# A change to a kernel

A Trainium2 kernel in Tile. Each change is traced through the code before it is run; then its result is given, and at the end why.

## The inputs

From the reference program:

~~~python
D_MODEL = 1024
BATCH = 1
SEQ = 512
DEPTH = 2
GRID_W = 64
CTX_LEN = 256
D_MIX = D_MODEL
POOL_WINDOWS = (2, 4, 8, 16)
D_POOL = D_MIX // 4
POOL_GROUP = D_POOL // len(POOL_WINDOWS)
SWA_HEADS = 4
SWA_KV_HEADS = 2
SWA_HEAD_DIM = 64
SWA_WINDOW = 128
BLOCK = 128
MLA_HEADS = 4
MLA_NOPE = 64
MLA_ROPE = 32
MLA_V = 64
MLA_Q_RANK = 256
MLA_KV_RANK = 128
SGU_HEADS = 4
SGU_WIDTH = D_MIX // 4
SGU_HEAD_DIM = SGU_WIDTH // SGU_HEADS
SGU_CHUNK = 128
D_FF = 4 * D_MODEL
ROPE_BASE = 10000.0
DN_ALPHA = (2 * DEPTH) ** 0.25
DN_BETA = (8 * DEPTH) ** -0.25
N_MOD = 6
EPS = 1e-6
W_POOL = D_POOL
W_SWA_Q = SWA_HEADS * SWA_HEAD_DIM
W_MLA_CQ = MLA_Q_RANK
W_SGU = 2 * SGU_WIDTH
W_SWA_KV = SWA_KV_HEADS * SWA_HEAD_DIM
W_MLA_CKV = MLA_KV_RANK
W_MLA_KR = MLA_ROPE
C_POOL = 0
C_SWA_Q = C_POOL + W_POOL
C_MLA_CQ = C_SWA_Q + W_SWA_Q
C_SGU = C_MLA_CQ + W_MLA_CQ
C_KV = C_SGU + W_SGU
C_SWA_K = C_KV
C_SWA_V = C_SWA_K + W_SWA_KV
C_MLA_CKV = C_SWA_V + W_SWA_KV
F32 = jnp.float32
def setup_inputs(seed: int = 0) -> dict:
    key = jax.random.key(seed)
    ks = jax.random.split(key, 32)
    L, D = DEPTH, D_MODEL
    def nrm(i, shape, s):
        return jax.random.normal(ks[i], shape, F32) * s
    gate_offset = jnp.repeat(jnp.array([0., 0., 1., 0., 0., 1.], F32), D)
    return {
        'x': nrm(0, (BATCH, SEQ, D), 1.0),
        'c': nrm(1, (BATCH, D), 1.0),
        'ctx': nrm(2, (BATCH, CTX_LEN, D), 1.0),
        'c_ctx': nrm(3, (D,), 1.0),
        'w_ada': nrm(4, (L, D, N_MOD * D), 0.25 * D ** -0.5),
        'b_ada': nrm(5, (L, N_MOD * D), 0.02) + gate_offset,
        'w_in': nrm(6, (L, D, D_IN), D ** -0.5),
        'pool_w': nrm(7, (L, len(POOL_WINDOWS), POOL_GROUP, POOL_GROUP), POOL_GROUP ** -0.5),
        'pool_scale': 1.0 + nrm(8, (L, D_POOL), 0.1),
        'swa_sink': nrm(9, (L, SWA_HEADS), 0.5),
        'mla_q_norm': 1.0 + nrm(10, (L, MLA_Q_RANK), 0.02),
        'mla_w_uq': nrm(11, (L, MLA_Q_RANK, MLA_HEADS * (MLA_NOPE + MLA_ROPE)), MLA_Q_RANK ** -0.5),
        'mla_kv_norm': 1.0 + nrm(12, (L, MLA_KV_RANK), 0.02),
        'mla_w_ukv': nrm(13, (L, MLA_KV_RANK, MLA_HEADS * (MLA_NOPE + MLA_V)), MLA_KV_RANK ** -0.5),
        'sgu_norm_g': 1.0 + nrm(14, (L, SGU_WIDTH), 0.02),
        'sgu_norm_b': nrm(15, (L, SGU_WIDTH), 0.02),
        'sgu_w': nrm(16, (L, SGU_HEADS, SGU_CHUNK, SGU_CHUNK), SGU_CHUNK ** -0.5),
        'sgu_b': 1.0 + nrm(17, (L, SGU_HEADS, SGU_CHUNK), 0.02),
        'w_out': nrm(18, (L, D_MIX, D), D_MIX ** -0.5 * DN_BETA),
        'ln1_g': 1.0 + nrm(19, (L, D), 0.02),
        'ln1_b': nrm(20, (L, D), 0.02),
        'w_ff1': nrm(21, (L, D, D_FF), D ** -0.5),
        'w_ff2': nrm(22, (L, D_FF, D), D_FF ** -0.5 * DN_BETA),
        'ln2_g': 1.0 + nrm(23, (L, D), 0.02),
        'ln2_b': nrm(24, (L, D), 0.02),
    }
def setup_inputs(seed=0):
    import zlib
    import numpy as np
    out = dict(_drawn_inputs(seed))
    spreads = {}
    factors = {'ctx': 3.365,
     'swa_sink': 35.816,
     'mla_q_norm': 8.0,
     'mla_kv_norm': 8.0,
     'sgu_norm_g': 8.0,
     'sgu_norm_b': 8.0,
     'sgu_b': 8.0}
    for name, (base, spread) in spreads.items():
        noise = np.random.default_rng([zlib.crc32(name.encode()), seed]).standard_normal(out[name].shape)
        drawn = base * np.exp(spread * noise) if base else spread * noise
        out[name] = __import__('jax').numpy.asarray(drawn.astype(out[name].dtype))
    for name, factor in factors.items():
        out[name] = (out[name] * factor).astype(out[name].dtype)
    return out
~~~

## The kernel

This version passes the check below. Parts that the changes do not touch are left out, as marked.

~~~python
import math
from contextlib import ExitStack
import numpy as np
import concourse.bass as bass
import concourse.tile as tile
from concourse import mybir
from concourse.masks import make_identity
F32 = mybir.dt.float32
F32R = mybir.dt.float32r
AF = mybir.ActivationFunctionType
ALU = mybir.AluOpType
AX = mybir.AxisListType
PSUM = bass.MemoryType.PSUM
DRAM = bass.MemoryType.DRAM
D = 1024
NL = 512
NC = 256
LT = NL // 128
CT = NC // 128
KT = D // 128
DEPTH = 2
DFF = 4096
EPS = 1e-6
ALPHA = (2 * DEPTH) ** 0.25
NEG = -1.0e30
SWA_SHUF = [i ^ 16 for i in range(32)]
MLA_SHUF = [i ^ 8 for i in range(32)]
N_RAW = 4
N_W = 8
N_Z = 18
N_T = 6
def _noSync():
    return mybir.DependencyInfo(mybir.DependencyClass.NoSync, mybir.DependencyReason.DATA)
class Trunk:
    def __init__(self, tc, ctx, A, out, dbg=None, stop=None):
        self.tc = tc
        self.nc = tc.nc
        self.A = A
# ... lines 39 to 42 left out
        self.pc = e(tc.tile_pool(name="pc", bufs=1))
        self.px = e(tc.tile_pool(name="px", bufs=6))
        self.pg = e(tc.tile_pool(name="pg", bufs=4))
        self.ph = e(tc.tile_pool(name="ph", bufs=16))
        self.pr = e(tc.tile_pool(name="pr", bufs=N_RAW))
        self.pw = e(tc.tile_pool(name="pw", bufs=N_W))
        self.pz = e(tc.tile_pool(name="pz", bufs=N_Z))
        self.pt = e(tc.tile_pool(name="pt", bufs=N_T))
        self.ps = e(tc.tile_pool(name="ps", bufs=4))
        self.pd = e(tc.tile_pool(name="pd", bufs=1, space=DRAM))
        self.pa = e(tc.tile_pool(name="pa", bufs=3, space=PSUM))
        self.pf = e(tc.tile_pool(name="pf", bufs=1, space=PSUM))
        self.p2 = e(tc.tile_pool(name="p2", bufs=2, space=PSUM))
    def nm(self, s):
        self.n += 1
        return f"{s}_{self.n}"
    def const(self, shape, dt, name):
        return self.pc.tile(shape, dt, name=name, tag=name)
    def X(self, shape, name):
        return self.px.tile(shape, F32, name=self.nm(name), tag="X")
    def G(self, shape, name):
        return self.pg.tile(shape, F32, name=self.nm(name), tag="G")
    def HL(self, name, dt=F32R):
        return self.ph.tile([128, NL], dt, name=self.nm(name), tag="HL")
    def HC(self, name, dt=F32R):
        return self.ph.tile([128, NC], dt, name=self.nm(name), tag="HC")
    def Z(self, name, dt=F32R):
        return self.pz.tile([128, NL + NC], dt, name=self.nm(name), tag="Z")
    def T(self, name, w=NL):
        return self.pt.tile([128, w], F32, name=self.nm(name), tag="T")
    def S1(self, name, w=1):
        return self.ps.tile([128, w], F32, name=self.nm(name), tag=name)
    def PA(self, name):
        return self.pa.tile([128, 512], F32, name=self.nm(name), tag="A")
    def PF(self, name):
        return self.pf.tile([128, 512], F32, name=self.nm(name), tag="F")
    def P2(self, name):
        return self.p2.tile([128, 1024], F32, name=self.nm(name), tag="S")
    def after(self, inst, prev):
        self.tc.add_manual_dep(inst.ins, prev.ins.name, _noSync(), reason="order")
    def mm(self, out, lhsT, rhs, start, stop):
        return self.nc.tensor.matmul(out, lhsT, rhs, start=start, stop=stop)
    def mm3(self, out, a, b, start, stop):
        i = self.mm(out, a[0], b[0], start, False)
        self.mm(out, a[0], b[1], False, False)
        self.last_mm = self.mm(out, a[1], b[0], False, stop)
        return i
    def split(self, hi, lo, src, scale=None):
        nc = self.nc
        if scale is None:
            nc.scalar.activation(out=hi, in_=src, func=AF.Copy)
            nc.vector.tensor_tensor(out=lo, in0=src, in1=hi.bitcast(F32), op=ALU.subtract)
        else:
            nc.scalar.activation(out=hi, in_=src, func=AF.Copy, scale=scale)
            nc.vector.scalar_tensor_tensor(
                out=lo, in0=src, scalar=scale, in1=hi.bitcast(F32), op0=ALU.mult, op1=ALU.subtract
            )
    def load_w(self, pieces, shape, name, gate=None):
        nc = self.nc
        raw = self.pr.tile(shape, F32, name=self.nm("raw" + name), tag="raw")
        for sl, src in pieces:
            nc.sync.dma_start(out=raw[sl], in_=src)
        hi = self.pw.tile(shape, F32R, name=self.nm("hi" + name), tag="W")
        lo = self.pw.tile(shape, F32R, name=self.nm("lo" + name), tag="W")
        i = nc.scalar.activation(out=hi, in_=raw, func=AF.Copy)
        if gate is not None:
            self.after(i, gate)
        nc.vector.tensor_tensor(out=lo, in0=raw, in1=hi.bitcast(F32), op=ALU.subtract)
        return hi, lo
    def rstd(self, out, var, scale=1.0):
        nc = self.nc
        v = self.S1("rv")
        nc.vector.tensor_scalar(out=v, in0=var, scalar1=scale, scalar2=EPS, op0=ALU.mult, op1=ALU.add)
        nc.gpsimd.tensor_tensor(out=out, in0=v, in1=self.mhalf, op=ALU.pow)
    def stats(self, src, chunks):
        nc = self.nc
        st = self.S1("bst", 6 * chunks)
        for i in range(chunks):
            nc.vector.bn_stats(out=st[:, 6 * i:6 * i + 6], in_=src(i))
        mv = self.S1("bmv", 2)
        nc.vector.bn_aggr(out=mv, in_=st)
        rs = self.S1("brs")
        self.rstd(rs, mv[:, 1:2])
        return mv[:, 0:1], rs
    def tr(self, out, in_, ident=None):
        return self.nc.tensor.transpose(out, in_, self.ident if ident is None else ident)
    def dump(self, name, ap):
        if name in self.dbg:
            self.nc.sync.dma_start(out=self.dbg[name], in_=ap)
    def setup(self):
        nc, A = self.nc, self.A
# ... lines 134 to 154 left out
    def setup_late(self):
        nc, A = self.nc, self.A
        self.identR = self.const([128, 128], F32R, "identR")
        nc.vector.tensor_copy(out=self.identR, in_=self.ident)
        mk = self.T("mk", 384)
        nc.sync.dma_start(out=mk, in_=A["mask"])
        self.mask = self.const([128, 384], F32R, "maskR")
        nc.vector.tensor_copy(out=self.mask, in_=mk)
    def ada(self, l, g, parts=((0, 1, 2, 3),), gates=None):
        nc, A = self.nc, self.A
        w = A["w_ada"][l].rearrange("(p k) n -> p k n", k=8)
        bsrc = A["b_ada"][l, 2048 * g:2048 * g + 2048].rearrange("(q j x) -> j q x", q=4, j=4)
        a = self.pc.tile([128, 4, 128], F32, name=self.nm("adaA"), tag="adaA", bufs=2)
        for part in parts:
            ps = self.PF("ada")
            for i, q in enumerate(part):
                c0 = 2048 * g + 512 * q
                for u in range(4):
                    wt = self.pr.tile([128, 2, 512], F32, name=self.nm("wada"), tag="raw")
# ... lines 174 to 186 left out
            bt = self.pr.tile([128, 4, 128], F32, name=self.nm("badab"), tag="raw")
# ... lines 188 to 199 left out
    def ada_cols(self, a, name, plus_one, parts=((0, 1, 2, 3),)):
        nc = self.nc
        mc = self.pc.tile([128, 16, 2], F32, name=self.nm(name), tag=name, bufs=2)
# ... lines 203 to 212 left out
    def gate_rows(self, a, half, streams):
        res = []
        for s in range(streams):
            d = self.pd.tile([1024], F32, name=self.nm("grow"), tag=self.nm("grow"))
            self.nc.sync.dma_start(
                out=d.rearrange("(q j x) -> j q x", q=2, j=4),
                in_=a[16 * s:16 * s + 97:32, 2 * half:2 * half + 2, :],
            )
            res.append(d)
        return res
    def ln_xn(self, x, dst, act=False):
        nc = self.nc
        m, rs = self.stats(lambda i: x[:, 512 * i:512 * i + 512], 2)
        if act:
            nb = self.S1("nmr")
            nc.vector.scalar_tensor_tensor(
                out=nb, in0=m, scalar=-1.0, in1=rs, op0=ALU.mult, op1=ALU.mult
            )
        for lo, hi, d in dst:
            if act:
                nc.scalar.activation(out=d, in_=x[:, lo:hi], func=AF.Identity, scale=rs, bias=nb)
            else:
                nc.vector.tensor_scalar(
                    out=d, in0=x[:, lo:hi], scalar1=m, scalar2=rs, op0=ALU.subtract, op1=ALU.mult
                )
    def affine_ln(self, x, g, b):
        nc = self.nc
        m, rs = self.stats(lambda i: x[:, 512 * i:512 * i + 512], 2)
        nc.vector.scalar_tensor_tensor(out=x, in0=x, scalar=m, in1=g, op0=ALU.subtract, op1=ALU.mult)
        nc.vector.scalar_tensor_tensor(out=x, in0=x, scalar=rs, in1=b, op0=ALU.mult, op1=ALU.add)
    def modT(self, xn, t0, t1, shift, scale, h, kts=range(KT)):
        nc = self.nc
        n = 128 * (t1 - t0)
        for kt in kts:
            pt = self.PA("hT")
            last = None
            for i in reversed(range(t0, t1)):
                j = self.tr(pt[:, 128 * (i - t0):128 * (i - t0) + 128], xn(i, kt))
                if last is not None:
                    self.after(j, last)
                last = j
            hi, lo = (t[:, 128 * t0:128 * t1] for t in h[kt])
            sc, sh = scale(kt), shift(kt)
            full = self.T("hfull")
            nc.scalar.activation(out=hi, in_=pt[:, :n], func=AF.Identity, scale=sc, bias=sh)
            nc.scalar.activation(out=full[:, :n], in_=pt[:, :n], func=AF.Identity, scale=sc, bias=sh)
            nc.vector.tensor_tensor(out=lo, in0=full[:, :n], in1=hi.bitcast(F32), op=ALU.subtract)
    def params(self, l):
        nc, A = self.nc, self.A
        dq = nc.scalar.dma_start
        P = {}
        def t(shape, name):
            return self.pc.tile(shape, F32, name=self.nm(name), tag=name)
        P["gq"] = t([128, 2], "gq")
        dq(out=P["gq"], in_=A["mla_q_norm"][l].rearrange("(k p) -> p k", p=128))
        nc.vector.tensor_scalar(
            out=P["gq"], in0=P["gq"], scalar1=96.0 ** -0.5, scalar2=None, op0=ALU.mult
        )
        P["gkv"] = t([128, 1], "gkv")
        dq(out=P["gkv"], in_=A["mla_kv_norm"][l].rearrange("(p o) -> p o", o=1))
        P["psc"] = t([128, 2], "psc")
        dq(out=P["psc"], in_=A["pool_scale"][l].rearrange("(k p) -> p k", p=128))
        P["sink"] = t([128, 4], "sink")
        dq(out=P["sink"], in_=A["swa_sink"][l].partition_broadcast(128))
        P["sgb"] = t([128, 2, 256], "sgb")
        dq(out=P["sgb"][:, 0, :], in_=A["sgu_norm_g"][l].partition_broadcast(128))
        dq(out=P["sgb"][:, 1, :], in_=A["sgu_norm_b"][l].partition_broadcast(128))
        P["bs"] = t([128, 2, 128], "bs")
        for h in range(4):
            r = 64 * (h % 2)
            dq(out=P["bs"][r:r + 64, h // 2, :], in_=A["sgu_b"][l, h].partition_broadcast(64))
        P["pw"] = t([128, 2, 128], "pw")
        nc.vector.memset(P["pw"], 0.0)
        for g in range(4):
            r = 64 * (g % 2)
            dq(out=P["pw"][r:r + 64, g // 2, r:r + 64], in_=A["pool_w"][l, g])
        P["swa_t"] = self.G([128, 2, 512], "swat")
        dq(out=P["swa_t"], in_=A["rope"][0])
        P["mla_t"] = self.G([128, 2, 512], "mlat")
        dq(out=P["mla_t"], in_=A["rope"][1])
        return P
    def rope(self, x, p0, p1, tab, shuf):
        nc = self.nc
        sh = self.T("rsh")
        nc.vector.stream_shuffle(sh[p0:p1, :NL], x[p0:p1, :NL], shuf)
        nc.vector.tensor_tensor(out=sh[p0:p1, :NL], in0=sh[p0:p1, :NL], in1=tab[p0:p1, 1, :], op=ALU.mult)
        nc.vector.tensor_tensor(out=x[p0:p1, :NL], in0=x[p0:p1, :NL], in1=tab[p0:p1, 0, :], op=ALU.mult)
        nc.vector.tensor_tensor(out=x[p0:p1, :NL], in0=x[p0:p1, :NL], in1=sh[p0:p1, :NL], op=ALU.add)
    def proj_T(self, l, hL, hC, c0, nf, evict, ctx_too, name):
        A = self.A
        w = A["w_in"][l].rearrange("(k p) n -> p k n", p=128)
        ku = 8 // nf
        big = self.P2(name)
# ... lines 306 to 310 left out
        for u in range(nf):
            W = self.load_w(
                [((slice(None),), w[:, ku * u:ku * u + ku, c0:c0 + 128 * nf])], [128, ku, 128 * nf], name
            )
            for f in range(nf):
                st = [[W[i][:, k, 128 * f:128 * f + 128] for i in range(2)] for k in range(ku)]
                for k in range(ku):
                    kt = ku * u + k
                    self.mm3(pl[f], st[k], hL[kt], kt == 0, kt == 7)
                if ctx_too:
                    for k in range(ku):
                        kt = ku * u + k
                        self.mm3(pc[f], st[k], hC[kt], kt == 0, kt == 7)
        for f in range(nf):
            evict(f, pl[f], pc[f] if ctx_too else None)
    def proj_tok(self, l, tiles, cols, ku, evict, name):
        A = self.A
        w = A["w_in"][l].rearrange("(k p) n -> p k n", p=128)
        n = sum(b - a for a, b in cols)
        outs = []
        for i in range(0, LT, 2):
            t = self.P2(name)
            outs += [t[:, 512 * j:512 * j + n] for j in range(2)]
        outs += [self.PA(name)[:, :n] for _ in range(len(tiles) - LT)]
        k0 = 0
        while k0 < 8:
            kn = min(ku, 8 - k0)
            pieces, o = [], 0
            for a, b in cols:
                pieces.append(((slice(None), slice(None), slice(o, o + b - a)), w[:, k0:k0 + kn, a:b]))
                o += b - a
            W = self.load_w(pieces, [128, kn, n], name)
            for (h, i), ps in zip(tiles, outs):
                for k in range(kn):
                    kt = k0 + k
                    s = [h[kt][j][:, 128 * i:128 * i + 128] for j in range(2)]
                    self.mm3(ps, s, [W[j][:, k, :] for j in range(2)], kt == 0, kt == 7)
            k0 += kn
        for j, ps in enumerate(outs):
            evict(j, ps)
    def softmax(self, S, lo, hi, keep):
        nc = self.nc
        nm = self.S1("nmax")
        nc.vector.tensor_reduce(out=nm, in_=S[:, lo:hi], axis=AX.X, op=ALU.max, negate=True)
        self.np = getattr(self, "np", 0) + 1
        if self.np % 3:
            p = self.pw.tile([128, 1024], F32, name=self.nm("p"), tag="W")
        else:
            p = self.G([128, 1024], "p")
        den = self.S1("den")
        self.last_exp = nc.scalar.activation(
            out=p[:, :hi - lo], in_=S[:, lo:hi], func=AF.Exp, bias=nm, accum_out=den
        )
        rec = self.S1("rec")
        nc.vector.reciprocal(out=rec, in_=den)
        nc.gpsimd.tensor_scalar(
            out=p[:, :keep], in0=p[:, :keep], scalar1=rec, scalar2=1.0, op0=ALU.mult, op1=ALU.mult
        )
        return p
# ... lines 370 to 384 left out
    def pv(self, O, pTs, vs, q0):
        nb = len(vs[0])
        for b in range(nb):
            for j in range(2):
                self.last_pv = self.mm(
                    O[64 * j:64 * j + 64, q0:q0 + 128], vs[j][b], pTs[j][:, 128 * b:128 * b + 128],
                    b == 0, b == nb - 1,
                )
    def mixers(self, l, P, hL, hC):
        nc, A = self.nc, self.A
        full = l == 0
        self.qk = []
        tl = [(hL, i) for i in range(LT)]
        tcx = [(hC, i) for i in range(CT)]
        yL, yC = [None] * KT, [None] * KT
        CQ = [self.X([128, 4, 256], "cqL"), self.X([128, 2, 256], "cqC") if full else None]
        VG = [self.G([128, 4, 256], "vgL"), self.G([128, 2, 256], "vgC") if full else None]
        junk = self.const_junk()
        def ev_b(j, ps):
            s, i = (0, j) if j < LT else (1, j - LT)
            ss, rs = self.S1("ssq"), self.S1("rsq")
            nc.scalar.activation(out=junk, in_=ps[:, 0:256], func=AF.Square, accum_out=ss)
# ... lines 407 to 409 left out
            nc.vector.tensor_scalar(
                out=CQ[s][:, i, :], in0=ps[:, 0:256], scalar1=rs, scalar2=None, op0=ALU.mult
            )
            m, r = self.stats(lambda _: v, 1)
            nc.vector.tensor_scalar(out=v, in0=v, scalar1=m, scalar2=r, op0=ALU.subtract, op1=ALU.mult)
            nc.gpsimd.tensor_tensor(out=v, in0=v, in1=P["sgb"][:, 0, :], op=ALU.mult)
            nc.gpsimd.tensor_tensor(out=v, in0=v, in1=P["sgb"][:, 1, :], op=ALU.add)
        self.proj_tok(l, tl + (tcx if full else []), [(512, 768), (1024, 1280)], 2, ev_b, "wb")
        U = [self.Z("u", F32) for _ in range(2)]
        def ev_u(f, pl, pc):
            nc.scalar.activation(out=U[f][:, :NL], in_=pl, func=AF.Gelu)
            if full:
                nc.scalar.activation(out=U[f][:, NL:], in_=pc, func=AF.Gelu)
        self.proj_T(l, hL, hC, 768, 2, ev_u, full, "wu")
        V = self.X([128, 6, 128], "v")
        CKV = self.X([128, 6, 160], "ckv")
        def ev_a(j, ps):
            nc.scalar.activation(out=V[:, j, :], in_=ps[:, 0:128], func=AF.Copy)
            ss, rs = self.S1("ssk"), self.S1("rsk")
            nc.scalar.activation(out=junk[:, :128], in_=ps[:, 128:256], func=AF.Square, accum_out=ss)
            self.rstd(rs, ss, 1.0 / 128)
            nc.vector.tensor_copy(out=CKV[:, j, 128:160], in_=ps[:, 256:288])
            nc.vector.tensor_scalar(
                out=CKV[:, j, 0:128], in0=ps[:, 128:256], scalar1=rs, scalar2=None, op0=ALU.mult
            )
        self.proj_tok(l, tl + tcx, [(1408, 1696)], 3, ev_a, "wa")
        KH = [self.Z("kh") for _ in range(2)]
        KL = [self.Z("kl") for _ in range(2)]
        def k_split(src, g, a, b):
            r = 64 * g
            o = 64 - r
            nc.scalar.activation(out=KH[g][r:r + 64, a:b], in_=src[r:r + 64], func=AF.Copy)
            nc.scalar.activation(out=KH[g][o:o + 64, a:b], in_=src[r:r + 64], func=AF.Copy)
            for d in (r, o):
                nc.vector.tensor_tensor(
                    out=KL[g][d:d + 64, a:b], in0=src[r:r + 64],
                    in1=KH[g][r:r + 64, a:b].bitcast(F32), op=ALU.subtract,
                )
        def ev_k(f, pl, pc):
            kf = self.T("kf")
            nc.scalar.activation(out=kf, in_=pl, func=AF.Copy)
            self.rope(kf, 0, 128, P["swa_t"], SWA_SHUF)
            for g in range(2):
                k_split(kf, g, 0, NL)
                k_split(pc, g, NL, NL + NC)
        self.proj_T(l, hL, hC, 1280, 1, ev_k, True, "wk")
        QS = [self.Z("qs") for _ in range(4)]
        def q_split(src, h, a, b, scale):
            r = 64 * (h % 2)
            o = 64 - r
            hi = QS[h][r:r + 64, a:b]
            nc.scalar.activation(out=hi, in_=src[r:r + 64], func=AF.Copy, scale=scale)
            nc.vector.scalar_tensor_tensor(
                out=QS[h][o:o + 64, a:b], in0=src[r:r + 64], scalar=scale, in1=hi.bitcast(F32),
                op0=ALU.mult, op1=ALU.subtract,
            )
        def ev_q(f, pl, pc):
            qf = self.T("qf")
            nc.scalar.activation(out=qf, in_=pl, func=AF.Copy)
            self.rope(qf, 0, 128, P["swa_t"], SWA_SHUF)
            for j in range(2):
                q_split(qf, 2 * f + j, 0, NL, 0.125)
                if full:
                    q_split(pc, 2 * f + j, NL, NL + NC, 0.125)
# ... lines 474 to 500 left out
        Wk = self.load_w([((slice(None),), A["mla_w_ukv"][l])], [128, 512], "ukv")
        VM = [self.X([128, 4, 256], "vmL"), self.X([128, 2, 256], "vmC")]
# ... lines 503 to 512 left out
        def mla_q(h, gate):
            QH, QL = self.Z("qh"), self.Z("ql")
# ... lines 515 to 536 left out
        def mla_k(h):
            Kh, Kl = self.Z("mkh"), self.Z("mkl")
            for a, b in ((0, NL), (NL, NL + NC)):
                pk = self.PA("uk")
                self.mm3(
                    pk[0:64, :b - a], [Wk[j][:, 128 * h:128 * h + 64] for j in range(2)],
                    [ckT[j][:, a:b] for j in range(2)], True, True,
                )
                self.split(Kh[0:64, a:b], Kl[0:64, a:b], pk[0:64, :b - a])
            self.split(Kh[64:96, :], Kl[64:96, :], krf[64:96, :])
            return Kh, Kl
        def mla_prep(hs, gate):
            q = [mla_q(h, gate) for h in hs]
            return list(zip(q, [mla_k(h) for h in hs]))
        first_qk = [None]
        def out_pair(O, n, ft, stream):
            if stream == 0:
                hi, lo = self.HL("yh"), self.HL("yl")
                yL[ft] = (hi, lo)
            else:
                hi, lo = self.HC("yh"), self.HC("yl")
                yC[ft] = (hi, lo)
            self.split(hi, lo, O[:, :n])
        def swa_pair(g):
            sc = P["sink"]
            O = self.PA("oswa")
            for i in range(LT):
# ... lines 564 to 568 left out
                for j in range(2):
                    h = 2 * g + j
                    S = self.P2("s")
# ... lines 572 to 586 left out
            if full:
                O = self.PA("oswc")
                for i in range(CT):
                    pTs = []
                    for j in range(2):
                        h = 2 * g + j
                        S = self.P2("sc")
# ... lines 594 to 602 left out
        def mla_pair(pr, QK):
            O = self.PA("omla")
            for i in range(LT):
                pTs, vs = [], []
                for j in range(2):
                    h = 2 * pr + j
                    (q, k) = QK[j]
                    S = self.P2("sm")
# ... lines 611 to 623 left out
            if full:
                O = self.PA("omlc")
                for i in range(CT):
                    pTs, vs = [], []
                    for j in range(2):
                        h = 2 * pr + j
                        (q, k) = QK[j]
                        S = self.P2("smc")
# ... lines 632 to 650 left out
    def const_junk(self):
        if not hasattr(self, "_junk"):
            self._junk = self.const([128, 256], mybir.dt.bfloat16, "junk")
        return self._junk
    def pool(self, l, P, hL, hC, yL, yC, full):
        nc, A = self.nc, self.A
        eng = nc.gpsimd
        jobs = []
        def ev(f, pl, pc):
            for stream, ps, n, c0 in ((0, pl, NL, 0), (1, pc, NC, NL)):
                if ps is None:
                    continue
                xp = self.pt.tile([128, NL + 16], F32, name=self.nm("xp"), tag="T")
# ... lines 664 to 670 left out
                a = self.pt.tile([128, NL + 16], F32, name=self.nm("pa"), tag="T")
                b = self.pt.tile([128, NL + 16], F32, name=self.nm("pb"), tag="T")
# ... lines 673 to 689 left out
        def finish():
            for f, stream, n, d in jobs:
                pp = self.PA("pl")
                self.mm(pp[:, :n], P["pw"][:, f, :], d, True, True)
                if stream == 0:
                    y = (self.HL("yh"), self.HL("yl"))
                    yL[f] = y
                else:
                    y = (self.HC("yh"), self.HC("yl"))
                    yC[f] = y
                self.split(y[0], y[1], pp[:, :n], P["psc"][:, f:f + 1])
        return finish
    def sgu(self, l, P, U, VG, yL, yC, full):
        nc, A = self.nc, self.A
        ws = self.T("ws")
# ... lines 705 to 707 left out
        pt = self.PA("wsT")
# ... lines 709 to 712 left out
        for stream, nt in ((0, LT), (1, CT)) if full else ((0, LT),):
            n = 128 * nt
            for f in range(2):
# ... lines 716 to 737 left out
                self.split(y[0], y[1], t[:, :n])
    def out_proj(self, l, yL, yC, x, xc, gl, gc, gate_inst):
        nc, A = self.nc, self.A
        w = A["w_out"][l].rearrange("(k p) n -> p k n", p=128)
        order = [6, 0, 2, 4]
        for n in range(2):
            Ws = [
                self.load_w([((slice(None),), w[:, k:k + 2, 512 * n:512 * n + 512])], [128, 2, 512], "wo",
                            self.last_exp if n == 0 else None)
                for k in order
            ]
            tiles = [(yL, i, x[i], gl) for i in range(LT)]
            if xc is not None:
                tiles += [(yC, i, xc[i], gc) for i in range(CT)]
            for y, i, xt, g in tiles:
                ps = self.PA("wo")
                first = None
                for u, k0 in enumerate(order):
                    for k in range(2):
                        s = [y[k0 + k][j][:, 128 * i:128 * i + 128] for j in range(2)]
                        f = self.mm3(ps, s, [Ws[u][j][:, k, :] for j in range(2)], u == 0 and k == 0,
                                     u == 3 and k == 1)
                        first = first or f
                if n == 0:
                    self.after(first, gate_inst)
                t = self.T("wot")
                sl = slice(512 * n, 512 * n + 512)
                nc.vector.tensor_tensor(out=t, in0=ps, in1=g[:, sl], op=ALU.mult)
                nc.gpsimd.tensor_tensor(out=xt[:, sl], in0=xt[:, sl], in1=t, op=ALU.add)
    def ffn(self, l, hL, hC, x, xc, gl, gc, done):
        nc, A = self.nc, self.A
        w1 = A["w_ff1"][l].rearrange("(k p) n -> p k n", p=128)
        w2 = A["w_ff2"][l].rearrange("(f p) n -> p f n", p=128)
        NCH = DFF // 512
        full = hC is not None
        def ff1(c):
            fs = []
            for f in range(4 * c, 4 * c + 4):
                W = self.load_w([((slice(None),), w1[:, :, 128 * f:128 * f + 128])], [128, 8, 128], "w1")
                ps = self.P2("ff1")
                Wk = [[W[j][:, k, :] for j in range(2)] for k in range(KT)]
                r = self.T("relu", 768)
                n = NL + NC if full else NL
                if c == 0:
                    parts = [(ps[:, 0:256], hL, 0), (ps[:, 512:768], hL, 256)]
                    views = [(r[:, :NL].rearrange("p (b x) -> p b x", b=2),
                              ps.rearrange("p (b x) -> p b x", b=2)[:, :, 0:256])]
                    if full:
                        pc = self.PA("ff1c")[:, :NC]
                        parts.append((pc, hC, 0))
                        views.append((r[:, NL:n], pc))
                else:
                    parts = [(ps[:, :NL], hL, 0)] + ([(ps[:, NL:n], hC, 0)] if full else [])
                    views = [(r[:, :n], ps[:, :n])]
                for o, h, t0 in parts:
                    t1 = t0 + o.shape[-1]
                    for k in range(KT):
                        self.mm3(o, Wk[k], [t[:, t0:t1] for t in h[k]], k == 0, k == 7)
                for o, i in views:
                    nc.scalar.activation(out=o, in_=i, func=AF.Relu)
                hi, lo = self.Z("fh"), self.Z("fl")
                nc.scalar.activation(out=hi[:, :n], in_=r[:, :n], func=AF.Square)
                nc.vector.tensor_tensor(out=r[:, :n], in0=r[:, :n], in1=r[:, :n], op=ALU.mult)
                nc.vector.tensor_tensor(
                    out=lo[:, :n], in0=r[:, :n], in1=hi[:, :n].bitcast(F32), op=ALU.subtract
                )
                fs.append((hi, lo))
            return fs
        tiles = [(128 * i, x[i], gl) for i in range(LT)]
        if full:
            tiles += [(NL + 128 * i, xc[i], gc) for i in range(CT)]
        def ff2_w(c, n):
            return [
                self.load_w(
                    [((slice(None),), w2[:, 4 * c + 2 * u:4 * c + 2 * u + 2, 512 * n:512 * n + 512])],
                    [128, 2, 512], "w2",
                )
                for u in range(2)
            ]
        def ff2_tile(fs, Ws, n, tile_, last):
            t0, xt, g = tile_
            sl = slice(512 * n, 512 * n + 512)
            ps = self.PA("ff2")
            for u in range(2):
                for k in range(2):
                    s = [fs[2 * u + k][j][:, t0:t0 + 128] for j in range(2)]
                    self.mm3(ps, s, [Ws[u][j][:, k, :] for j in range(2)], u == 0 and k == 0,
                             u == 1 and k == 1)
            t = self.T("fft")
            nc.vector.tensor_tensor(out=t, in0=ps, in1=g[:, sl], op=ALU.mult)
            eng = nc.gpsimd if last else nc.vector
            eng.tensor_tensor(out=xt[:, sl], in0=xt[:, sl], in1=t, op=ALU.add)
        def ff2(c, fs):
            if c < NCH - 1:
                for n in range(2):
                    Ws = ff2_w(c, n)
                    for tl in tiles:
                        ff2_tile(fs, Ws, n, tl, False)
            else:
                Ws = [ff2_w(c, n) for n in range(2)]
                for j, tl in enumerate(tiles):
                    for n in range(2):
                        ff2_tile(fs, Ws[n], n, tl, True)
                    done(j)
        cur = ff1(0)
        for c in range(NCH):
            nxt = ff1(c + 1) if c + 1 < NCH else None
            ff2(c, cur)
            cur = nxt
    def bcast_rows(self, src, name):
        t = self.G([128, 1024], name)
        i = self.nc.scalar.dma_start(out=t, in_=src.partition_broadcast(128))
        self.tc.keep_in_program_order(i)
        return t
    def run(self):
        nc, A = self.nc, self.A
        self.setup()
        x = [self.X([128, 1024], "x") for _ in range(LT)]
        xc = [self.X([128, 1024], "xc") for _ in range(CT)]
# ... lines 857 to 860 left out
        mc = [self.ada_cols(a, "mc0", (1,), halves), None, None]
        for i in range(CT):
            nc.sync.dma_start(out=xc[i], in_=A["ctx"][0, 128 * i:128 * i + 128, :])
        xs = self.pd.tile([NL, D], F32, name="xs")
        for t in x + xc:
            self.ln_xn(t, [(0, 1024, t)])
        def col(m, b, s):
            return lambda kt: m[:, b + kt, s:s + 1]
        def hl():
            return [(self.HL("hh"), self.HL("hl")) for _ in range(KT)]
        def hc():
            return [(self.HC("hh"), self.HC("hl")) for _ in range(KT)]
        hL, hC = hl(), hc()
        for kts in (range(0, 4), range(4, 8)):
            self.modT(lambda i, kt: x[i][:, 128 * kt:128 * kt + 128], 0, LT, col(mc[0], 0, 0),
                      col(mc[0], 8, 0), hL, kts)
        self.modT(lambda i, kt: xc[i][:, 128 * kt:128 * kt + 128], 0, CT, col(mc[0], 0, 1),
                  col(mc[0], 8, 1), hC)
        self.setup_late()
        for l in range(DEPTH):
            last = l == DEPTH - 1
            P = self.params(l)
            yL, yC = self.mixers(l, P, hL, hC)
            gate_inst = self.last_pv
            ns = 1 if last else 2
            nu = 32 if last else 48
            gates = [self.qk[i * len(self.qk) // nu] for i in range(nu)]
            a1 = self.ada(l, 1, gates=gates)
            mc[1] = self.ada_cols(a1, "mc1", ())
            gr1 = self.gate_rows(a1, 0, ns)
            a2 = self.ada(l, 2, gates=gates)
# ... lines 892 to 906 left out
            for t in x + (xc or []):
                nc.gpsimd.tensor_scalar(out=t, in0=t, scalar1=ALPHA, scalar2=1.0, op0=ALU.mult, op1=ALU.mult)
            gl = self.bcast_rows(gr1[0], "gate")
            gc = None if last else self.bcast_rows(gr1[1], "gate")
            g1, b1 = self.bcast_rows(A["ln1_g"][l], "ln1g"), self.bcast_rows(A["ln1_b"][l], "ln1b")
            self.out_proj(l, yL, yC, x, xc, gl, gc, gate_inst)
            def norm1(t):
                self.affine_ln(t, g1, b1)
                a, b = self.T("xn"), self.T("xn")
                self.ln_xn(t, [(0, 512, a), (512, 1024, b)], True)
                nc.gpsimd.tensor_scalar(out=t, in0=t, scalar1=ALPHA, scalar2=1.0, op0=ALU.mult, op1=ALU.mult)
                return a, b
            hL, hC = hl(), None
            for t0 in (0, 2):
                xn = {i: norm1(x[i]) for i in range(t0, t0 + 2)}
                self.modT(lambda i, kt: xn[i][kt // 4][:, 128 * (kt % 4):128 * (kt % 4) + 128], t0, t0 + 2,
                          col(mc[1], 8, 0), col(mc[2], 0, 0), hL)
            if not last:
                hC = hc()
                xn = {i: norm1(xc[i]) for i in range(CT)}
                self.modT(lambda i, kt: xn[i][kt // 4][:, 128 * (kt % 4):128 * (kt % 4) + 128], 0, CT,
                          col(mc[1], 8, 1), col(mc[2], 0, 1), hC)
            gl = self.bcast_rows(gr2[0], "gate")
            gc = None if last else self.bcast_rows(gr2[1], "gate")
            g2, b2 = self.bcast_rows(A["ln2_g"][l], "ln2g"), self.bcast_rows(A["ln2_b"][l], "ln2b")
            hLn, hCn = (None, None) if last else (hl(), hc())
            def done(j):
                t = x[j] if j < LT else xc[j - LT]
                self.affine_ln(t, g2, b2)
                if last:
                    nc.sync.dma_start(out=self.out[128 * j:128 * j + 128, :], in_=t)
                    return
                if j < LT:
                    nc.sync.dma_start(out=xs[128 * j:128 * j + 128, :], in_=t)
                self.ln_xn(t, [(0, 1024, t)], True)
                if j in (1, 3):
                    self.modT(lambda i, kt: x[i][:, 128 * kt:128 * kt + 128], j - 1, j + 1, col(mc0, 0, 0),
                              col(mc0, 8, 0), hLn)
                if j == LT + CT - 1:
                    self.modT(lambda i, kt: xc[i][:, 128 * kt:128 * kt + 128], 0, CT, col(mc0, 0, 1),
                              col(mc0, 8, 1), hCn)
            self.ffn(l, hL, hC, x, xc, gl, gc, done)
            hL, hC = hLn, hCn
def _rope_tables():
    t = np.arange(NL)
    row = (t // 64).astype(np.float32)
    col = (t % 64).astype(np.float32)
    out = np.zeros((2, 128, 2, NL), np.float32)
    for k, d_rot in ((0, 64), (1, 32)):
        d_ax = d_rot // 2
        half = d_ax // 2
        inv = (np.float32(10000.0) ** (-np.arange(0, d_ax, 2, dtype=np.float32) / np.float32(d_ax))).astype(np.float32)
        for p in range(128):
            d = p % d_rot
            pos = row if d < d_ax else col
            e = d % d_ax
            ang = (pos * inv[e % half]).astype(np.float32).astype(np.float64)
            out[k, p, 0] = np.cos(ang)
            out[k, p, 1] = np.sin(ang) * (-1.0 if e < half else 1.0)
    return out
def _mask():
    i = np.arange(128)[:, None]
    j = np.arange(128)[None, :]
    m = np.zeros((128, 384), np.float32)
    m[:, 0:128] = np.where(j >= i, 0.0, NEG)
    m[:, 256:384] = np.where(j <= i, 0.0, NEG)
    return m
def _rcnt():
    out = np.zeros((2, 128, NL + NC), np.float32)
    for f in range(2):
        for g in range(2):
            w = (2, 4, 8, 16)[2 * f + g]
            for n, c0 in ((NL, 0), (NC, NL)):
                t = np.arange(n)
                cnt = np.clip(t + w // 2, 0, n) - np.clip(t - w // 2, 0, n)
                out[f, 64 * g:64 * g + 64, c0:c0 + n] = (1.0 / cnt.astype(np.float32))[None]
    return out
_INS = ['x', 'c', 'ctx', 'c_ctx', 'w_ada', 'b_ada', 'w_in', 'pool_w', 'pool_scale', 'swa_sink',
        'mla_q_norm', 'mla_w_uq', 'mla_kv_norm', 'mla_w_ukv', 'sgu_norm_g', 'sgu_norm_b',
        'sgu_w', 'sgu_b', 'w_out', 'ln1_g', 'ln1_b', 'w_ff1', 'w_ff2', 'ln2_g', 'ln2_b']
def kernel(**inputs):
# ... lines 988 to 990 left out
    arrays, A = {}, {}
# ... lines 992 to 995 left out
    for name, a in data.items():
        arrays[f"in_{name}"] = a
        A[name] = nc.dram_tensor(f"in_{name}", a.shape, mybir.dt.from_np(a.dtype), kind="ExternalInput").ap()
    out = nc.dram_tensor("out_0", (NL, D), F32, kind="ExternalOutput").ap()
# ... lines 1000 to 1005 left out
~~~

## The check

Each version is built for the chip and then run in the instruction-level simulator with its race detector on. The run must end, and the outputs must be finite and agree with the reference within bounds. A version can fail by a data race, a semaphore race, a deadlock, NaN or inf, wrong values, a read of memory that it has not written, or a refusal by the build. The simulator fills memory that was never written with NaN and refuses most reads of bytes that still belong to an earlier tile. Tile gives a tile its slot at its first write; tiles of one tag take their slots in the order in which the code first writes them, while other ready work may be reordered; a deadlock over slots is found when the kernel is built.

## Change 1, to the kernel above

~~~diff
--- before.py
+++ after.py
@@ -323,31 +323,33 @@
                         self.mm3(pc[f], st[k], hC[kt], kt == 0, kt == 7)
         for f in range(nf):
             evict(f, pl[f], pc[f] if ctx_too else None)
-    def proj_tok(self, l, tiles, cols, ku, evict, name):
+    def proj_tok(self, l, groups, cols, ku, evict, name):
         A = self.A
         w = A["w_in"][l].rearrange("(k p) n -> p k n", p=128)
         n = sum(b - a for a, b in cols)
-        outs = []
-        for i in range(0, LT, 2):
-            t = self.P2(name)
-            outs += [t[:, 512 * j:512 * j + n] for j in range(2)]
-        outs += [self.PA(name)[:, :n] for _ in range(len(tiles) - LT)]
-        k0 = 0
-        while k0 < 8:
-            kn = min(ku, 8 - k0)
+        Ws = []
+        for k0 in range(0, KT, ku):
+            kn = min(ku, KT - k0)
             pieces, o = [], 0
             for a, b in cols:
                 pieces.append(((slice(None), slice(None), slice(o, o + b - a)), w[:, k0:k0 + kn, a:b]))
                 o += b - a
             W = self.load_w(pieces, [128, kn, n], name)
-            for (h, i), ps in zip(tiles, outs):
-                for k in range(kn):
-                    kt = k0 + k
-                    s = [h[kt][j][:, 128 * i:128 * i + 128] for j in range(2)]
-                    self.mm3(ps, s, [W[j][:, k, :] for j in range(2)], kt == 0, kt == 7)
-            k0 += kn
-        for j, ps in enumerate(outs):
-            evict(j, ps)
+            Ws += [[W[j][:, k, :] for j in range(2)] for k in range(kn)]
+        for prep, tiles in groups:
+            if prep is not None:
+                prep()
+            big = self.P2(name) if len(tiles) > 1 else None
+            outs = []
+            for x, (h, i, j) in enumerate(tiles):
+                ps = (big[:, 512 * x:512 * x + n] if len(tiles) > 1 else self.PA(name)[:, :n])
+                outs.append(ps)
+            for kt in range(KT):
+                for (h, i, j), ps in zip(tiles, outs):
+                    s = [t[:, 128 * i:128 * i + 128] for t in h[kt]]
+                    self.mm3(ps, s, Ws[kt], kt == 0, kt == KT - 1)
+            for (h, i, j), ps in zip(tiles, outs):
+                evict(j, ps)
     def softmax(self, S, lo, hi, keep):
         nc = self.nc
         nm = self.S1("nmax")
@@ -390,12 +392,11 @@
                     O[64 * j:64 * j + 64, q0:q0 + 128], vs[j][b], pTs[j][:, 128 * b:128 * b + 128],
                     b == 0, b == nb - 1,
                 )
-    def mixers(self, l, P, hL, hC):
+    def mixers(self, l, P, hL, hC, preps):
         nc, A = self.nc, self.A
         full = l == 0
         self.qk = []
-        tl = [(hL, i) for i in range(LT)]
-        tcx = [(hC, i) for i in range(CT)]
+        gr = [[(hL, 0, 0), (hL, 1, 1)], [(hL, 2, 2), (hL, 3, 3)], [(hC, 0, 4), (hC, 1, 5)]]
         yL, yC = [None] * KT, [None] * KT
         CQ = [self.X([128, 4, 256], "cqL"), self.X([128, 2, 256], "cqC") if full else None]
         VG = [self.G([128, 4, 256], "vgL"), self.G([128, 2, 256], "vgC") if full else None]
@@ -414,7 +415,10 @@
             nc.vector.tensor_scalar(out=v, in0=v, scalar1=m, scalar2=r, op0=ALU.subtract, op1=ALU.mult)
             nc.gpsimd.tensor_tensor(out=v, in0=v, in1=P["sgb"][:, 0, :], op=ALU.mult)
             nc.gpsimd.tensor_tensor(out=v, in0=v, in1=P["sgb"][:, 1, :], op=ALU.add)
-        self.proj_tok(l, tl + (tcx if full else []), [(512, 768), (1024, 1280)], 2, ev_b, "wb")
+        gb = list(zip(preps, gr))
+        self.proj_tok(l, gb if full else gb[:2], [(512, 768), (1024, 1280)], 2, ev_b, "wb")
+        if not full:
+            preps[2]()
         U = [self.Z("u", F32) for _ in range(2)]
         def ev_u(f, pl, pc):
             nc.scalar.activation(out=U[f][:, :NL], in_=pl, func=AF.Gelu)
@@ -432,7 +436,7 @@
             nc.vector.tensor_scalar(
                 out=CKV[:, j, 0:128], in0=ps[:, 128:256], scalar1=rs, scalar2=None, op0=ALU.mult
             )
-        self.proj_tok(l, tl + tcx, [(1408, 1696)], 3, ev_a, "wa")
+        self.proj_tok(l, [(None, g) for g in gr], [(1408, 1696)], 3, ev_a, "wa")
         KH = [self.Z("kh") for _ in range(2)]
         KL = [self.Z("kl") for _ in range(2)]
         def k_split(src, g, a, b):
@@ -764,44 +768,65 @@
                 sl = slice(512 * n, 512 * n + 512)
                 nc.vector.tensor_tensor(out=t, in0=ps, in1=g[:, sl], op=ALU.mult)
                 nc.gpsimd.tensor_tensor(out=xt[:, sl], in0=xt[:, sl], in1=t, op=ALU.add)
-    def ffn(self, l, hL, hC, x, xc, gl, gc, done):
+    def ffn(self, l, hL, hC, x, xc, gl, gc, mod2, done):
         nc, A = self.nc, self.A
         w1 = A["w_ff1"][l].rearrange("(k p) n -> p k n", p=128)
         w2 = A["w_ff2"][l].rearrange("(f p) n -> p f n", p=128)
         NCH = DFF // 512
         full = hC is not None
+        def ff1_w(f):
+            W = self.load_w([((slice(None),), w1[:, :, 128 * f:128 * f + 128])], [128, 8, 128], "w1")
+            return [[W[j][:, k, :] for j in range(2)] for k in range(KT)]
+        def ff1_mm(o, h, t0, W):
+            t1 = t0 + o.shape[-1]
+            for k in range(KT):
+                self.mm3(o, W[k], [t[:, t0:t1] for t in h[k]], k == 0, k == KT - 1)
+        def ff1_out(views):
+            r = self.T("relu", 768)
+            n = max(b for (a, b), _ in views)
+            for (a, b), i in views:
+                o = r[:, a:b]
+                if len(i.shape) == 3:
+                    o = o.rearrange("p (b x) -> p b x", b=2)
+                nc.scalar.activation(out=o, in_=i, func=AF.Relu)
+            hi, lo = self.Z("fh"), self.Z("fl")
+            nc.scalar.activation(out=hi[:, :n], in_=r[:, :n], func=AF.Square)
+            nc.vector.tensor_tensor(out=r[:, :n], in0=r[:, :n], in1=r[:, :n], op=ALU.mult)
+            nc.vector.tensor_tensor(out=lo[:, :n], in0=r[:, :n], in1=hi[:, :n].bitcast(F32), op=ALU.subtract)
+            return hi, lo
         def ff1(c):
             fs = []
             for f in range(4 * c, 4 * c + 4):
-                W = self.load_w([((slice(None),), w1[:, :, 128 * f:128 * f + 128])], [128, 8, 128], "w1")
+                W = ff1_w(f)
                 ps = self.P2("ff1")
-                Wk = [[W[j][:, k, :] for j in range(2)] for k in range(KT)]
-                r = self.T("relu", 768)
+                ff1_mm(ps[:, :NL], hL, 0, W)
+                if full:
+                    ff1_mm(ps[:, NL:NL + NC], hC, 0, W)
                 n = NL + NC if full else NL
-                if c == 0:
-                    parts = [(ps[:, 0:256], hL, 0), (ps[:, 512:768], hL, 256)]
-                    views = [(r[:, :NL].rearrange("p (b x) -> p b x", b=2),
-                              ps.rearrange("p (b x) -> p b x", b=2)[:, :, 0:256])]
-                    if full:
-                        pc = self.PA("ff1c")[:, :NC]
-                        parts.append((pc, hC, 0))
-                        views.append((r[:, NL:n], pc))
-                else:
-                    parts = [(ps[:, :NL], hL, 0)] + ([(ps[:, NL:n], hC, 0)] if full else [])
-                    views = [(r[:, :n], ps[:, :n])]
-                for o, h, t0 in parts:
-                    t1 = t0 + o.shape[-1]
-                    for k in range(KT):
-                        self.mm3(o, Wk[k], [t[:, t0:t1] for t in h[k]], k == 0, k == 7)
-                for o, i in views:
-                    nc.scalar.activation(out=o, in_=i, func=AF.Relu)
-                hi, lo = self.Z("fh"), self.Z("fl")
-                nc.scalar.activation(out=hi[:, :n], in_=r[:, :n], func=AF.Square)
-                nc.vector.tensor_tensor(out=r[:, :n], in0=r[:, :n], in1=r[:, :n], op=ALU.mult)
-                nc.vector.tensor_tensor(
-                    out=lo[:, :n], in0=r[:, :n], in1=hi[:, :n].bitcast(F32), op=ALU.subtract
-                )
-                fs.append((hi, lo))
+                fs.append(ff1_out([((0, n), ps[:, :n])]))
+            return fs
+        def ff1_first():
+            fs = []
+            mod2(0, 2, 0)
+            Ws = [ff1_w(f) for f in range(2)]
+            pss = [self.P2("ff1") for _ in range(2)]
+            for f in range(2):
+                ff1_mm(pss[f][:, 0:256], hL, 0, Ws[f])
+            mod2(2, 4, 0)
+            for f in range(4):
+                if f >= 2:
+                    Ws.append(ff1_w(f))
+                    pss.append(self.P2("ff1"))
+                    ff1_mm(pss[f][:, 0:256], hL, 0, Ws[f])
+                ff1_mm(pss[f][:, 512:768], hL, 256, Ws[f])
+                views = [((0, NL), pss[f].rearrange("p (b x) -> p b x", b=2)[:, :, 0:256])]
+                if full:
+                    if f == 0:
+                        mod2(0, CT, 1)
+                    pc = self.PA("ff1c")[:, :NC]
+                    ff1_mm(pc, hC, 0, Ws[f])
+                    views.append(((NL, NL + NC), pc))
+                fs.append(ff1_out(views))
             return fs
         tiles = [(128 * i, x[i], gl) for i in range(LT)]
         if full:
@@ -839,7 +864,7 @@
                     for n in range(2):
                         ff2_tile(fs, Ws[n], n, tl, True)
                     done(j)
-        cur = ff1(0)
+        cur = ff1_first()
         for c in range(NCH):
             nxt = ff1(c + 1) if c + 1 < NCH else None
             ff2(c, cur)
@@ -877,10 +902,11 @@
         self.modT(lambda i, kt: xc[i][:, 128 * kt:128 * kt + 128], 0, CT, col(mc[0], 0, 1),
                   col(mc[0], 8, 1), hC)
         self.setup_late()
+        preps = [None] * 3
         for l in range(DEPTH):
             last = l == DEPTH - 1
             P = self.params(l)
-            yL, yC = self.mixers(l, P, hL, hC)
+            yL, yC = self.mixers(l, P, hL, hC, preps)
             gate_inst = self.last_pv
             ns = 1 if last else 2
             nu = 32 if last else 48
@@ -912,20 +938,16 @@
             self.out_proj(l, yL, yC, x, xc, gl, gc, gate_inst)
             def norm1(t):
                 self.affine_ln(t, g1, b1)
-                a, b = self.T("xn"), self.T("xn")
-                self.ln_xn(t, [(0, 512, a), (512, 1024, b)], True)
+                a, b = self.Z("xn", F32), self.Z("xn", F32)
+                self.ln_xn(t, [(0, 512, a[:, :512]), (512, 1024, b[:, :512])], True)
                 nc.gpsimd.tensor_scalar(out=t, in0=t, scalar1=ALPHA, scalar2=1.0, op0=ALU.mult, op1=ALU.mult)
                 return a, b
-            hL, hC = hl(), None
-            for t0 in (0, 2):
-                xn = {i: norm1(x[i]) for i in range(t0, t0 + 2)}
-                self.modT(lambda i, kt: xn[i][kt // 4][:, 128 * (kt % 4):128 * (kt % 4) + 128], t0, t0 + 2,
-                          col(mc[1], 8, 0), col(mc[2], 0, 0), hL)
-            if not last:
-                hC = hc()
-                xn = {i: norm1(xc[i]) for i in range(CT)}
-                self.modT(lambda i, kt: xn[i][kt // 4][:, 128 * (kt % 4):128 * (kt % 4) + 128], 0, CT,
-                          col(mc[1], 8, 1), col(mc[2], 0, 1), hC)
+            hL, hC = hl(), None if last else hc()
+            xn = [norm1(t) for t in x + (xc or [])]
+            def mod2(t0, t1, s):
+                o = LT * s
+                self.modT(lambda i, kt: xn[o + i][kt // 4][:, 128 * (kt % 4):128 * (kt % 4) + 128], t0, t1,
+                          col(mc[1], 8, s), col(mc[2], 0, s), hC if s else hL)
             gl = self.bcast_rows(gr2[0], "gate")
             gc = None if last else self.bcast_rows(gr2[1], "gate")
             g2, b2 = self.bcast_rows(A["ln2_g"][l], "ln2g"), self.bcast_rows(A["ln2_b"][l], "ln2b")
@@ -939,13 +961,12 @@
                 if j < LT:
                     nc.sync.dma_start(out=xs[128 * j:128 * j + 128, :], in_=t)
                 self.ln_xn(t, [(0, 1024, t)], True)
-                if j in (1, 3):
-                    self.modT(lambda i, kt: x[i][:, 128 * kt:128 * kt + 128], j - 1, j + 1, col(mc0, 0, 0),
-                              col(mc0, 8, 0), hLn)
-                if j == LT + CT - 1:
-                    self.modT(lambda i, kt: xc[i][:, 128 * kt:128 * kt + 128], 0, CT, col(mc0, 0, 1),
-                              col(mc0, 8, 1), hCn)
-            self.ffn(l, hL, hC, x, xc, gl, gc, done)
+            def mod1(t0, t1, s):
+                src = xc if s else x
+                self.modT(lambda i, kt: src[i][:, 128 * kt:128 * kt + 128], t0, t1, col(mc0, 0, s),
+                          col(mc0, 8, s), hCn if s else hLn)
+            preps = [lambda: mod1(0, 2, 0), lambda: mod1(2, 4, 0), lambda: mod1(0, CT, 1)]
+            self.ffn(l, hL, hC, x, xc, gl, gc, mod2, done)
             hL, hC = hLn, hCn
 def _rope_tables():
     t = np.arange(NL)
~~~

### Trace

1. The diff, hunk by hunk.
 - `proj_tok`: takes `groups` of `(prep, tiles)`. It loads all weights first (tag W, 8 slots; raw, 4 slots). Each group then takes one P2 tile (tag S, 2 slots of two banks) and evicts at once.
 - `mixers`: new `preps` argument, `gr` replaces `tl`/`tcx`, and `preps[2]()` runs when not full.
 - `ffn`: new `mod2`; `ff1` is split into helpers; `ff1_first` handles chunk 0 (tags S, A, W, T, Z).
 - `run`: `preps = [None] * 3`; `norm1` writes `xn` to Z (18 slots) rather than T; `mod2` and `mod1` are closures; the `modT` calls leave `done`.

2. `proj_tok`, weights. For "wb", `range(0, 8, 2)` gives k0 = 0, 2, 4, 6, each with kn = 2. Four `load_w` calls make 8 W tiles of [128, 2, 512], exactly N_W = 8. `Ws` gets 2 entries per trip, so `Ws[0..7]` maps kt to its slab. For "wa", ku = 3: k0 = 0, 3, 6 with kn = 3, 3, 2 gives 6 W tiles and again 8 entries. Could a ninth W tile be needed while the eight are held? Between the loads and the last group only `prep`, matmuls and `evict` run. `modT` writes A, T and h; the printed part of `ev_b` writes CQ, statistics and `v`; neither takes W. Next is `load_w` in `proj_T`, written after the last reader. The 8 slots suffice, with no spare. The raw tile of each load is released by its own copy and subtract, so four raw slots cycle.

3. `proj_tok`, PSUM. Every group has two tiles, so `big` is always a P2 and the PA branch is not taken. x = 0 uses columns 0 to n, x = 1 uses 512 to 512+n; n is 512 or 288, so each tile keeps to one bank of 2 KiB. The kt loop interleaves two open accumulation groups. The Trainium skill's PSUM page says a starting matmul clears the bits of its whole bank over the written quadrants. Does one group's start clear the other's? `512 * x` puts them in different banks, so no. kt = 0 starts, kt = 1..6 adds, kt = 7 ends. The third group's P2 waits for the first group's evictions, which are written earlier in the loop.

4. `mixers`, indices. `gr` carries (h, block, j): (hL,0,0) … (hL,3,3), (hC,0,4), (hC,1,5). `ev_b` maps j = 4, 5 to stream 1, rows 0 and 1, which fit `cqC` [128, 2, 256]. With l = 1, `gb[:2]` keeps j below 4, so `CQ[1] = None` is not touched. `ev_a` receives j = 0..5 into `V[:, j, :]`, six rows. Whether a left-out line of `mixers` still names `tl` or `tcx` is not printed, so nothing is claimed on it.

5. Preps and late binding. At l = 0, `preps` is three None values and `full` is true, so `preps[2]()` is not called. At the end of l = 0 the lambdas capture `mod1`, which looks up `x`, `xc`, `mc0`, `hLn`, `hCn` in `run` when called. The calls come inside `mixers` at l = 1. Have the names moved by then? `hLn, hCn = (None, None)` for the last layer is executed after `mixers`; `hL, hC = hLn, hCn` passes the same lists. Any rebinding of `x`, `xc` or `mc0` among the left-out lines of the loop also lies below the `mixers` call. The l = 0 objects are therefore used.

6. First reads of `hL` and `hC` at l = 1. Group 0 reads columns 0..255 after `mod1(0, 2, 0)` wrote them for all 8 kt. Group 1 reads 256..511 after `mod1(2, 4, 0)`. "wu" reads all 512 of hL; `pc` is not used there since full is false. "wa" group 2 reads hC, written by `preps[2]()`. "wk" follows. No column is read unwritten.

7. X slots at l = 1. Six slots hold four x and two xc tiles, whose last readers are now the transposes in the preps. `CQ[0]` is first written in group 0's `ev_b`. Is a slot free by then? `mod1(0, 2, 0)` is written before it and is the last reader of x[0] and x[1], so two slots come free with nothing depending on CQ. By the time V and CKV are written, all preps have been issued, and all six old tiles can be released. The store of x to `xs` precedes the in-place `ln_xn`, as a tracked write after read. No cycle forms over X.

8. HL and HC. Sixteen slots each. `hLn` now gets its first writes after every `ff1` of layer 0, so the sixteen old hL tiles are already finished. `mod2(0, 2, 0)` first writes hL after `out_proj` has read yL. hC's first write is at f == 0, after yC's readers. This is a later demand than before, not an earlier one.

9. Z slots. `norm1` on four x and two xc tiles writes 12 Z tiles at l = 0; the mixers' Z users precede. 12 of 18 are live. Do fh/fl run short? In `ff1_first`, `mod2(0,2,0)` ends four, `mod2(2,4,0)` four more, and `mod2(0, CT, 1)` at f == 0 the last four, all written before the first `ff1_out`. So fh/fl of chunk 0 (8) and chunk 1 (8) total 16, under 18. At l = 1 only the x tiles matter if xc is None: 8 tiles. The slice `a[:, :512]` is what `mod2` reads, 128 * (kt % 4) up to 512; the unwritten 512..767 stays unread. The transpose still takes an F32 source with the same identity.

10. `ff1_first`, PSUM. `pss[0]`, `pss[1]` hold both P2 slots while `mod2(2, 4, 0)` works in A and T. f = 0: columns 512..767 are filled, `pc` in A, then `ff1_out` reads everything. f = 1 likewise. f = 2 appends a third P2, whose slot was freed by f = 0's relu, written earlier. Columns 0..255 lie in one bank and 512..767 in the other, so the second start does not clear the first group's bits. `ff1_mm` takes t0 = 0 or 256 and width 256; hL slices agree with the two mod2 halves.

11. `ff1_first`, weights and views. Two W pairs, then two more: 8 tiles. The 3-D view [128, 2, 256] meets `r[:, 0:512].rearrange(..., b=2)`, the same shape. n = max(512, 768) = 768 when full, otherwise 512, and every column of `r` up to n is written before Square. Chunks 1 to 7 use `ps[:, :NL]` and `ps[:, NL:NL+NC]`, one bank each, then read `ps[:, :n]`.

12. `mod2` and G. At its calls inside `ffn`, `hL`, `hC`, `xn` and `mc` in `run` are still this layer's. `o = LT * s` selects xn[4], xn[5] for s = 1. The `bcast_rows` DMAs for gl, gc, g2, b2 reuse four G slots whose readers (`out_proj`, all `norm1`) are written before them. No reader of g1 or b1 moved behind those DMAs, so the kept program order closes no loop.

13. T and statistics. `hfull` is written and read within one kt trip; `relu` within `ff1_out`. `xn` no longer holds T slots, so demand falls. The S1 values of each `norm1` are consumed in the same call.

14. Weighing. No fault was followed to a failure. The riskiest new access is the delayed read of x, xc and mc0 by the layer-1 preps into hLn/hCn; it is closed by `gb = list(zip(preps, gr))`, which issues each of the first two preps before its group, and by `preps[2]()` before "wa", together with `hLn` being rebound only after `mixers`. The second risk, W at exactly 8 tiles in "wb", closes because no W user stands between loads and last group. The remaining doubt lies in left-out lines. The forecast is a pass.

Verdict before the run: it passes the check (chance of passing: 86 in 100).

### Result

The version passed the check.

## Why change 1 passed

A near version deadlocked:

~~~text
DeadlockException: Deadlock detected!
Tile hT_1043_4470 (needed by I-4471, InstMatmult from kernel.py::128) is waiting for a slot of tag 'A' of pool 'pa' (bufs=3); all of that tag's slots are held by hT_1037_4449, hT_1039_4456, hT_1041_4463.
Tile ff1_1104_4799 (needed by I-4800, InstMatmult from kernel.py::84) is waiting for a slot of tag 'S' of pool 'p2' (bufs=2); all of that tag's slots are held by ff1_1059_4517, ff1_1060_4518.
Tile xn_972_4339 (needed by I-4352, InstActivation from kernel.py::233) is waiting for a slot of tag 'T' of pool 'pt' (bufs=6); all of that tag's slots are held by xn_939_4258, xn_940_4259, xn_950_4285, xn_951_4286, xn_961_4312, xn_962_4313.
[cut]
~~~

From that version to this one:

~~~diff
--- before.py
+++ after.py
@@ -939,6 +939,6 @@
             def norm1(t):
                 self.affine_ln(t, g1, b1)
-                a, b = self.T("xn"), self.T("xn")
-                self.ln_xn(t, [(0, 512, a), (512, 1024, b)], True)
+                a, b = self.Z("xn", F32), self.Z("xn", F32)
+                self.ln_xn(t, [(0, 512, a[:, :512]), (512, 1024, b[:, :512])], True)
                 nc.gpsimd.tensor_scalar(out=t, in0=t, scalar1=ALPHA, scalar2=1.0, op0=ALU.mult, op1=ALU.mult)
                 return a, b
~~~

The easiest place to break is `xn = [norm1(t) for t in x + (xc or [])]`: it keeps every normalised tile alive until `mod2`, two per token tile, so 12 at l = 0 and 8 at l = 1. The protecting line is `a, b = self.Z("xn", F32), self.Z("xn", F32)`: Z has 18 slots, and T only 6.

The near version used T. Its message shows three `xn` pairs holding all six T slots, while `xn_972_4339`, of the fourth tile, waits. The holders are released only by the transposes in `mod2`. Each kt trip of `modT` also writes `hfull`, a T tile written in code after all the `xn`. By first-write order it must wait behind `xn_972_4339`, so each hT tile cannot finish. Three hT tiles then fill tag A. The `hfull` link is likely, since the message is cut; the held tiles are printed. The waiting `ff1` tile on tag S follows from the same stop.

In Z the 12 tiles fit. `ff1_first` issues every `mod2` before its first `ff1_out`, so `fh`/`fl` follow the last `xn` reader. The kernel before the change could use T because it ran `norm1` two tiles at a time: four of six slots.

The deciding rule, first-write slot order within a tag, comes from the check's statement.

On a chip. No chip run of this version is shown, and a pass in the simulator leaves that open.

The trace in hindsight. The forecast was right. Step 9 decided it, with step 13: 12 of 18 Z slots live, all `xn` readers before the first `ff1_out`, and T freed of `xn`. Step 14 ranked the layer-1 preps and the W count above this; the near version's run shows the `xn` slots were where it broke.

Recounts agree: eight W tiles in "wb", 16 `fh`/`fl` tiles for two chunks, four G slots.

The result settles that no left-out line of `mixers` broke on `tl` or `tcx` (step 4), and that the late-bound preps, relying on unprinted bindings in `run` (step 5), give right values. The left-out lines of `ev_b` in step 2 raised no W demand that stopped the build.

To carry over. When a change computes all tiles up front that were made and used in pairs, count the live tiles against that tag's slots, and check whether their readers need a later tile of the same tag.
